# Two-layer network: differential and cross attention, state-space scan, gated feed-forward

A Trainium2 kernel in raw Bass, and a series of changes to it. Each change is traced through the code, then its result is given.

The kernel runs two layers over 256 rows of width 1024, each layer a `Fori` trip on every engine. Weights stream in units through a ring of four slots, are split into high and low parts, and feed the projections on the tensor engine. `layer_plan` attaches smaller steps to the units, and each engine's `step` emits only its own share of a step, so attention, convolution and scan work runs between weight units. These steps share the banks `S[0]` to `S[3]`, handed out by `take` and given back through `side_free`. Counting semaphores and drains order everything else, including the `RF` and `RB` row buffers of the scan.

## The inputs

The reference program's inputs, by name, type and shape:

~~~text
x: float32 [1, 256, 1024]
mem: float32 [1, 256, 1024]
mix_norm_g: float32 [2, 1024]
w_in: float32 [2, 1024, 12352]
da_lambda_q1: float32 [2, 64]
da_lambda_k1: float32 [2, 64]
da_lambda_q2: float32 [2, 64]
da_lambda_k2: float32 [2, 64]
da_subln_g: float32 [2, 128]
ssm_conv_w: float32 [2, 5, 3072]
ssm_conv_b: float32 [2, 3072]
ssm_dt_bias: float32 [2, 2, 32]
ssm_A_log: float32 [2, 2, 32]
ssm_D: float32 [2, 32]
ssm_norm_g: float32 [2, 2048]
mem_norm_g: float32 [2, 1024]
w_mem_kv: float32 [2, 1024, 2048]
w_branch: float32 [2, 4096, 1024]
w_out: float32 [2, 1024, 1024]
ffn_norm_g: float32 [2, 1024]
w_ffn_in: float32 [2, 1024, 5632]
w_ffn_out: float32 [2, 2816, 1024]
final_norm_g: float32 [1024]
~~~

## The kernel

This version passes the check below. Parts that the changes do not touch are left out, as marked.

~~~python
import math
from contextlib import ExitStack
import concourse.bass as bass
from concourse import mybir
F32 = mybir.dt.float32
F32R = mybir.dt.float32r
BF16 = mybir.dt.bfloat16
U32 = mybir.dt.uint32
ACT = mybir.ActivationFunctionType
ALU = mybir.AluOpType
AX = mybir.AxisListType
P = 128
D = 1024
T = 256
NT = T // P
KT = D // P
DEPTH = 2
EPS = 1e-6
HEADS, HALF = 8, 4
DH = 64
XH = 4
SH, SG = 32, 4
HPG = SH // SG
INNER = 2 * D
CONV = 5
FFN = 2816
FT = FFN // P
DA_Q, DA_K, DA_V = 0, D, 2 * D
# ... lines 29 to 33 left out
CONV_T = (INNER + 2 * SG * P) // P
RING = 4
LOOKAHEAD = 3
UT = 2
UC = 512
def lambda_init(layer):
    return 0.8 - 0.6 * math.exp(-0.3 * layer)
def slope(head):
    return 2.0 ** (-(head + 1))
def layer_groups():
# ... lines 44 to 59 left out
GROUPS = layer_groups()
FIRST_UNIT = [sum(x[2] for x in GROUPS[:i]) for i in range(len(GROUPS))]
UNITS = sum(x[2] for x in GROUPS)
NGROUPS = len(GROUPS)
UNIT_GROUP = [i for i, x in enumerate(GROUPS) for _ in range(x[2])]
assert UNITS % RING == 0 and NGROUPS % 2 == 0
GI = {(x[0], x[1]): i for i, x in enumerate(GROUPS)}
N_FFN = FT // 2
FFN_FIRST = 1
FFN_LOOP = (N_FFN - 2) // 2
def layer_plan():
    after = {}
    def put(u, *step):
        after.setdefault(u, []).append(step)
# ... lines 74 to 82 left out
        put(u + 4 + 3 * h, "xa_values", h)
    put(u + 6, "dt_sums", 0)
    put(u + 7, "cs_turn", 0)
    put(u + 9, "cs_base", 0)
    u = FIRST_UNIT[GI["q", 1]]
    for h in range(HEADS):
        at = u + (1 + 3 * h if h < HALF else 4 * h)
        put(at, "da_scores", h)
        put(at + 2, "da_combine", h)
        put(at + 3 + (h >= HALF), "da_turn", h)
        put(at + 4 + (h >= HALF), "da_values", h)
    put(u + 15, "da_norm", 0)
    put(u + 17, "da_out", 0)
    put(u + 19, "da_out", 1)
    put(u + 34, "da_norm", 1)
    put(u + 37, "da_out", 2)
    put(u + 39, "da_out", 3)
    u = FIRST_UNIT[GI["xbc", 0]]
    for b in range(CONV_T // 4):
        put(u + 4 * b + 4, "conv", 2 * b)
        put(u + 4 * b + 5, "conv", 2 * b + 1)
        put(u + 4 * b + 6, "conv_silu", b)
        if b < INNER // P // 4:
            put(u + 4 * b + 9, "xs_turn", 2 * b)
            put(u + 4 * b + 10, "xs_turn", 2 * b + 1)
    u = FIRST_UNIT[GI["z", 0]]
    ticks = SG * NT * 4
    start, per = u + 5, 1.28
    put(u + 3, "cb_diag", 0)
    put(u + 4, "d_gain", 0)
    for q in range(0, ticks, 2):
        put(start + int(per * q) - 4, "rows", q // 2)
        put(start + int(per * q) - 2, "diff", q // 2)
        put(start + int(per * q) - 1, "decay_exp", q // 2)
    for g in range(SG):
        put(start + int(per * 8 * g) - 2, "cb", g)
    for q in range(ticks + 3):
        at = start + int(per * q)
        if q % 4 == 1 and q > 1:
            put(at, "off", q // 4 - 1)
        if q < ticks:
            if q % 4 == 2:
                put(at, "scale", q // 4)
            if q % 2 == 1:
                put(at, "decay", q // 2)
        if q >= 3 and q % 2 == 1:
            put(at, "diag", q // 2 - 1)
        if q >= 6 and q % 4 == 2:
            put(at, "assemble", q // 4 - 1)
            if q in (18, 34):
                put(at + 1, "ssm_norm", q // 32)
        if q in (23, 24, 27, 28):
            put(at, "ssm_out", (23, 24, 27, 28).index(q))
    for r in range(4):
        put(at + 3 + r, "ssm_out", 4 + r)
    put(FIRST_UNIT[GI["gate1", 1]] + 1, "mrg_turn", 0)
# ... lines 139 to 150 left out
AFTER = layer_plan()
def pool_splits(u):
    u %= UNITS
    mixing = FIRST_UNIT[GI["q", 0]] <= u < FIRST_UNIT[GI["gate1", 1]]
    return u % 2 == 1 and not mixing
SIDE_USES = [18, 17, 33, 36]
PAR_LOADS, ROW_LOADS = 7, 7
def build(nc, x, mem, mix_norm_g, w_in, lq1, lk1, lq2, lk2, subln_g, conv_w, conv_b, dt_bias, A_log, D_skip,
# ... lines 159 to 161 left out
    with ctx:
        def sb(name, cols, dtype=F32):
            return ctx.enter_context(nc.sbuf_tensor(name, [P, cols], dtype))
        def sem(name):
            return ctx.enter_context(nc.semaphore(name))
# ... lines 167 to 174 left out
        par, lp = sb("par", 3 * P), sb("lp", 192)
        rows, lrow = sb("rows", 2 * 160), sb("lrow", 160)
        dist = sb("dist", NT * T, BF16)
        ident = sb("ident", P)
        upR, loR, onesR = (sb(n, P, F32R) for n in ("upR", "loR", "onesR"))
        cboff_t = sb("cboff", T)
        cs_rows = nc.dram_tensor("cs_rows", (NT, 2 * SH, P), F32, kind="Internal").ap()
        small = sb("small", 96)
        junk = sb("junk", UC, BF16)
        def v3(ap, n):
            return ap.rearrange("p (a b) -> p a b", a=n)
        xN = v3(xN_t[:, :], NT)
        hH, hL = v3(hH_t[:, :], KT), v3(hL_t[:, :], KT)
        actH, actL = v3(actH_t[:, :], 32), v3(actL_t[:, :], 32)
        raw = raw_t[:, :].rearrange("p (s k c) -> p s k c", s=RING, k=UT)
        wH = wH_t[:, :].rearrange("p (s k c) -> p s k c", s=RING, k=UT)
        wL = wL_t[:, :].rearrange("p (s k c) -> p s k c", s=RING, k=UT)
        DA_A, SSM_A, XA_A, MEM_A, MRG_A = 0, 8, 24, 22, 0
        mkT, mvN, xqT = v3(regA[:, 0:2048], KT), v3(regA[:, 2048:4096], NT), v3(regA[:, 4096:6144], KT)
# ... lines 194 to 207 left out
        RF = [v3(scr[:, at:at + 512], 4) for at in (0, 512)]
        RB = [v3(scr[:, at:at + 512], 4) for at in (1024, 1536, 2048, 4096, 4608)]
# ... lines 210 to 237 left out
        PS = [ctx.enter_context(nc.psum_tensor(f"PS{i}", [P, 1024], F32)) for i in range(2)]
        S = [ctx.enter_context(nc.psum_tensor(f"S{i}", [P, 512], F32)) for i in range(4)]
# ... lines 240 to 263 left out
            "conv_done", "silu_done", "xs_turned", "xs_ready"))
        dt_abs, dt_exp, dt_u1, dt_ln, a_ready, cs_done, cs_sub, cs_exp, dt_ready = (sem(n) for n in (
            "dt_abs", "dt_exp", "dt_u1", "dt_ln", "a_ready", "cs_done", "cs_sub", "cs_exp", "dt_ready"))
        cb_done, cb_ready, diff_done, exp_done, m_done, diag_done = (sem("ssm_" + n) for n in (
            "cb", "cb_ready", "diff", "exp", "m", "diag"))
        rowf_in = [sem(f"rowf_in{b}") for b in range(len(RF))]
        rowb_in = [sem(f"rowb_in{b}") for b in range(len(RB))]
        cst_turned, cst_copied, cst_stored, log_done = (sem(n) for n in (
            "cst_turned", "cst_copied", "cst_stored", "dt_log"))
        prod_done, cbdiag_done, dgain_done = sem("cb_prod"), sem("cb_diag"), sem("d_gain")
        xw_done, off_done, xsd_done, y_done, st_done, sd_done, n_done, yt_done, g_done, gh_done, ssm_y = (
            sem("ssm_" + n) for n in ("xw", "off", "xsd", "y", "st", "sd", "n", "yt", "g", "gh", "out"))
        sg_used, br_done = sem("sg_used"), sem("br_done")
        mrg_sum, mrg_turned, mrg_h, mrg_ready = (sem("mrg_" + n) for n in ("sum", "turned", "h", "ready"))
        gate_scaled, gate_done, up_done, hid_h, hid_ready = (sem(n) for n in (
            "gate_scaled", "gate_done", "up_done", "hid_h", "hid_ready"))
        fin_in, fin_sq, fin_sum, fin_std, fin_done = (sem("fin_" + n) for n in ("in", "sq", "sum", "std", "done"))
        w_in_v = w_in.rearrange("l (k p) c -> l p k c", p=P)
        w_kv_v = w_mem_kv.rearrange("l (k p) c -> l p k c", p=P)
# ... lines 283 to 286 left out
        def cols(view, lay, k, col, n=UC):
            return view[lay, :, k:k + UT, col:col + n]
# ... lines 289 to 305 left out
        def use(lay, u):
            return lay * (UNITS // RING) + u // RING
        def used_after(lay, g):
            return lay * (NGROUPS // 2) + g // 2 + 2
        def wait_full(eng, lay, g, extra=0):
            u = FIRST_UNIT[g] + GROUPS[g][2] - 1
            eng.wait_ge(unit_used[u % RING], use(lay, u) + extra + 2)
        def wait_evacuated(eng, lay, kind, b):
            g = GI[kind, b]
            eng.wait_ge(psum_free[g % 2], used_after(lay, g))
# ... lines 316 to 330 left out
        def hidden_tiles(i, c):
            return bass.ds((4 * i + 2 * (FFN_FIRST + c // 4)) * T, 2 * T)
        def tick(i):
            return i // 4, i // 2 % 2, i % 2
        def landed(lay, i, bufs):
            return 16 * (len(range(i % len(bufs), 4 * SG, len(bufs))) * lay + i // len(bufs) + 1)
        block = ctx.enter_context(nc.Block())
        @block.sync
        def _(sp):
            def load_mem():
                for t in range(NT):
                    sp.dma_start(memN[:, t, :], mem[0, P * t:P * (t + 1), :]).then_inc(mem_in[t], 16)
            load_mem()
            sp.dma_start(prm[0:120, 0:DEPTH, :], conv_w.rearrange("l t (c q) -> (t c) l q", q=P)).then_inc(par_in, 16)
            sp.dma_start(prm[120:128, 0:DEPTH, :], mem_norm_g.rearrange("l (c q) -> c l q", q=P)
                         ).then_inc(par_in, 16)
            at = 0
            for v in (conv_b, mix_norm_g, ffn_norm_g, ssm_norm_g):
                src = v.rearrange("l (c q) -> (l c) q", q=P)
                sp.dma_start(prm[at:at + src.shape[0], 2, :], src).then_inc(par_in, 16)
                at += src.shape[0]
            sp.dma_start(prm[112:114, 2, :], subln_g).then_inc(par_in, 16)
            def load(lay, u, extra=0, col=None):
                slot = u % RING
# ... lines 355 to 357 left out
                kind, b = GROUPS[g][:2]
                sp.wait_ge(l_done[slot], n + 1)
                sp.sem_inc(sp_pace, 1)
                if kind == "ffn":
# ... lines 362 to 366 left out
                elif kind == "dt":
                    dst = raw[:, slot].rearrange("p k c -> p (k c)")[:, 0:256].rearrange("p (k c) -> p k c", k=4)
                    sp.dma_start(dst, w_in_v[lay, :, 4 * c:4 * c + 4, DT0:DT0 + 64]).then_inc(raw_in[slot], 32)
                else:
                    src = unit_source(1 - lay if u >= UNITS else lay, g, c)
                    sp.dma_start(raw[:, slot], src).then_inc(raw_in[slot], 32)
            for u in range(LOOKAHEAD):
                load(0, u)
            with sp.Fori(0, DEPTH) as lay:
                def ffn_loads(g):
                    u0 = FIRST_UNIT[g]
                    with sp.Fori(0, FFN_LOOP) as i:
                        for c in range(8):
                            load(lay, u0 + c + LOOKAHEAD, 2 * i, FFN_FIRST + 2 * i + (c + LOOKAHEAD) // 4)
                def step(lay, kind, i):
                    if kind == "mem_load":
                        sp.wait_ge(y_done, 8 * lay + 8)
                        sp.sem_inc(sp_pace, 1)
                        load_mem()
                    elif kind == "rows":
                        g, c, hf = tick(i)
                        if i == 0:
                            sp.wait_ge(cst_stored, 16 * lay + 16)
                            sp.wait_ge(da_pv, HEADS * lay + HEADS)
                        elif i >= len(RF):
                            sp.wait_ge(diff_done, 16 * lay + i - len(RF) + 1)
                        if i == 3:
                            sp.wait_ge(conv_done, 6 * lay + 6)
                        elif i >= len(RB):
                            sp.wait_ge(diag_done, 16 * lay + i - len(RB) + 1)
                        sp.sem_inc(sp_pace, 1)
                        q = slice(HPG * g + 4 * hf, HPG * g + 4 * hf + 4)
                        sp.dma_start(RF[i % len(RF)], cs_rows[c, q, :].partition_broadcast(P)
                                     ).then_inc(rowf_in[i % len(RF)], 16)
                        q = slice(SH + HPG * g + 4 * hf, SH + HPG * g + 4 * hf + 4)
                        sp.dma_start(RB[i % len(RB)], cs_rows[c, q, :].partition_broadcast(P)
                                     ).then_inc(rowb_in[i % len(RB)], 16)
                each_step(lambda u, g, c: load(lay, u + LOOKAHEAD), lambda g: None, lambda *s: step(lay, *s), ffn_loads)
            sp.wait_ge(hid_ready, N_FFN * DEPTH)
            sp.dma_start(gB, final_norm_g.partition_broadcast(P)).then_inc(fin_in, 16)
            for t in range(NT):
                sp.wait_ge(fin_done, t + 1)
                sp.dma_start(out[0, P * t:P * (t + 1), :], xN[:, t, :]).then_inc(stored, 16)
            sp.wait_ge(stored, 32)
        @block.tensor
        def _(pe):
            side = [0, 0, 0, 0]
            def take(lay, bank):
                pe.wait_ge(side_free[bank], lay * side_uses[bank] + side[bank] + 1)
                side[bank] += 1
            def mm(o, l, r, first, last):
                return nc.tensor.matmul(o, l, r, start=first, stop=last, skip_group_check=True)
            def turn(dst, src):
                for k in range(2):
                    for t in range(NT):
                        at = T * k + P * t
                        ins = nc.tensor.transpose(dst[:, at:at + P], src(t, k), ident[:, :])
                return ins
            def mem_turn(n, b):
                take(0 if n is None else n, b)
                pe.wait_ge(mem_scaled, 1 if n is None else n + 2)
                turn(S[b], lambda t, k: memN[:, t, P * (2 * b + k):P * (2 * b + k + 1)]).then_inc(mem_turned, 1)
            pe.wait_ge(ident_ready, 1)
# ... lines 430 to 437 left out
            def operand(kind):
                if kind in ("mk", "mv"):
                    return actH, actL, MEM_A
                if kind.startswith("br"):
                    return actH, actL, {"br0": DA_A, "br1": SSM_A, "br2": XA_A}[kind]
                if kind == "out":
                    return actH, actL, MRG_A
                if kind == "down":
                    return actH, actL, 0
                return hH, hL, 0
# ... lines 448 to 507 left out
            def step(lay, kind, i):
# ... lines 509 to 540 left out
                elif kind == "xa_turn":
                    take(lay, 2)
                    pe.wait_ge(xa_p, XH * lay + i + 1)
                    for k in range(2):
                        for t in range(NT):
                            ins = nc.tensor.transpose(S[2][:, T * k + P * t:T * k + P * (t + 1)],
                                                      sc[i % 2][:, T * t + P * k:T * t + P * (k + 1)], ident[:, :])
                    ins.then_inc(xa_turned, 1)
                elif kind == "xa_values":
                    take(lay, 3)
                    pe.wait_ge(xa_copied, XH * lay + i + 1)
                    for e in range(2):
                        for k in range(2):
                            ins = mm(S[3][:, T * e:T * (e + 1)],
                                     mvN[:, k, T * i + P * e:T * i + P * (e + 1)], attT[:, k, :], k == 0, k == 1)
                    ins.then_inc(xa_pv, 1)
                elif kind == "da_scores":
                    half, j = i // HALF, i % HALF
                    if j == 0:
                        wait_evacuated(pe, lay, "k", half)
                        wait_evacuated(pe, lay, "v", half)
                    for m in range(2):
                        take(lay, m)
                        r = slice(DH * m, DH * (m + 1))
                        for t in range(NT):
                            ins = mm(S[m][:, T * t:T * (t + 1)], qT[half][r, j, P * t:P * (t + 1)],
                                     kT[half][r, j, :], True, True)
                    ins.then_inc(da_sc, 1)
                elif kind == "da_turn":
                    take(lay, 2)
                    pe.wait_ge(da_att, HEADS * lay + i + 1)
                    for k in range(2):
                        for t in range(NT):
                            ins = nc.tensor.transpose(S[2][:, T * k + P * t:T * k + P * (t + 1)],
                                                      sc[i % 2][:, T * t + P * k:T * t + P * (k + 1)], ident[:, :])
                    ins.then_inc(da_turned, 1)
                elif kind == "da_values":
                    half, j = i // HALF, i % HALF
                    take(lay, 2)
                    pe.wait_ge(da_copied, HEADS * lay + i + 1)
                    for t in range(NT):
                        for k in range(2):
# ... lines 583 to 601 left out
                elif kind == "dt_sums":
# ... lines 603 to 610 left out
                    mm(S[0][:, P:2 * P], onesR[:, :], aH_t[:, :], True, False)
                    mm(S[0][:, P:2 * P], onesR[:, :], aL_t[:, :], False, True).then_inc(cs_done, 1)
                elif kind == "cs_turn":
                    take(lay, 1)
                    pe.wait_ge(cs_sub, lay + 1)
                    nc.tensor.transpose(S[1][:, 0:P], cs, ident[:, :]).then_inc(cst_turned, 1)
                elif kind == "cb_diag":
                    take(lay, 2)
# ... lines 619 to 657 left out
            def ffn_units(lay, g):
                u0 = FIRST_UNIT[g]
                with pe.Fori(0, FFN_LOOP) as i:
                    for c in range(8):
                        unit(lay, u0 + c, g + c // 4, c % 4, 2 * i, i)
# ... lines 663 to 669 left out
        def _(act):
# ... lines 671 to 680 left out
            def split_h(lay, u, extra=0):
                slot = u % RING
                n = use(lay, u) + extra
                act.wait_ge(raw_in[slot], 32 * (n + 1))
                act.wait_ge(unit_used[slot], n + 1)
                if GROUPS[UNIT_GROUP[u % UNITS]][0] == "dt":
                    q = slice(0, 256)
                else:
                    q = slice(0, UT * UC)
                nc.scalar.copy(wH[:, slot].rearrange("p k c -> p (k c)")[:, q],
                               raw[:, slot].rearrange("p k c -> p (k c)")[:, q]).then_inc(h_done[slot], 1)
            def evac(lay, g, extra=0):
# ... lines 693 to 706 left out
                elif kind == "xbc":
                    wait_full(act, lay, g)
                    if b == 0:
                        act.wait_ge(da_copied, HEADS * lay + 1)
                    else:
                        act.wait_ge(conv_done, 6 * lay + b)
# ... lines 713 to 717 left out
                elif kind.startswith("gate"):
                    wait_full(act, lay, g)
                    before = sum(x[0].startswith("br") for x in GROUPS[:g])
                    if before:
                        act.wait_ge(sg_used, 6 * lay + before)
                    nc.scalar.activation(sg, src[:, :], ACT.Tanh, scale=0.5).then_inc(psum_free[pair], 1)
            def layout_of(kind):
                return "N" if kind in ("mv", "v") else "T"
            def hidden(lay, g, tile, extra=0):
                n = N_FFN * lay + (g - GI["ffn", 0]) + 2 * extra
                act.wait_ge(gate_scaled, n + 1)
                nc.scalar.activation(sg[:, 0:512], sg[:, 0:512], ACT.Silu).then_inc(gate_done, 1)
                act.wait_ge(up_done, n + 1)
                nc.scalar.copy(actH_t[:, tile], hid).then_inc(hid_h, 1)
            def mem_stats(n):
                if n is None:
                    act.wait_ge(ident_ready, 1)
                for t in range(NT):
                    act.wait_ge(mem_in[t], 16 if n is None else 16 * (n + 2))
                    nc.scalar.activation(mtmp[:, D * t:D * (t + 1)], memN[:, t, :], ACT.Square,
                                         accum_out=ms[:, t:t + 1])
# ... lines 739 to 744 left out
                else:
                    act.drain()
                nc.scalar.activation(mr, ms, ACT.Sqrt, bias=eps, scale=1.0 / D).then_inc(mem_std, 1)
            def mem_high(n, b):
                act.wait_ge(mem_g, b + 1 if n is None else 4 * n + 4 + b + 1)
                nc.scalar.copy(actH[:, MEM_A + 2 * b:MEM_A + 2 * b + 2, :], v3(mtmp[:, 512 * b:512 * (b + 1)], 2)
                               ).then_inc(mem_h, 1)
            def square_half(h):
                for t in range(NT):
                    nc.scalar.activation(squares[2 * h + t], xN[:, t, UC * h:UC * (h + 1)], ACT.Square,
                                         accum_out=xss[:, 2 * h + t:2 * h + t + 1])
                return act.drain()
            def high_turned(b, gain):
                for k in range(2):
                    ins = nc.scalar.activation(hH[:, 2 * b + k, :], S[b][:, T * k:T * (k + 1)], ACT.Copy,
                                               scale=gain[:, 2 * b + k:2 * b + k + 1])
                return ins
            def step(lay, kind, i):
                if kind == "norm_square":
                    for h in range(2):
                        act.wait_ge(x_half, 4 * lay + 1 + h)
                        done = square_half(h)
                    done.then_inc(sq_done, 1)
                elif kind == "norm_sum":
                    act.wait_ge(sum_done, lay + 1)
                    nc.scalar.activation(xsum, xsum, ACT.Sqrt, bias=eps, scale=1.0 / D).then_inc(std_done, 1)
                elif kind == "norm_turn":
                    act.wait_ge(h_turned, 4 * lay + i + 1)
                    high_turned(i, p_mix).then_inc(hh_done, 1)
                elif kind == "mrg_turn":
                    for b in range(2 * i, 2 * i + 2):
                        act.wait_ge(mrg_turned, 4 * lay + b + 1)
                        nc.scalar.activation(actH[:, MRG_A + 2 * b:MRG_A + 2 * b + 2, :], v3(S[b][:, :], 2),
                                             ACT.Copy, scale=0.5).then_inc(mrg_h, 1)
                elif kind == "ffn_input":
                    for b in range(2 * i, 2 * i + 2):
                        act.wait_ge(f_turned, 4 * lay + b + 1)
                        high_turned(b, p_ffn).then_inc(f_high, 1)
                    square_half(i).then_inc(f_sq, 1)
                elif kind == "ffn_sum":
                    act.wait_ge(f_sum, lay + 1)
                    nc.scalar.activation(xsum, xsum, ACT.Sqrt, bias=eps, scale=1.0 / D).then_inc(f_std, 1)
                elif kind == "mem_scale":
                    mem_stats(lay)
                elif kind == "mem_split":
                    mem_high(lay, i)
                elif kind == "xa_scores":
                    b = i % 2
                    act.wait_ge(xa_max, XH * lay + i + 1)
                    for t in range(NT):
                        ins = nc.scalar.activation(sc[b][:, T * t:T * (t + 1)], S[b][:, T * t:T * (t + 1)], ACT.Exp,
                                                   bias=nmx[b][:, t:t + 1], scale=1.0 / 16.0,
                                                   accum_out=sm[b][:, t:t + 1])
                    ins.then_inc(side_free[b], 1)
                    act.drain().then_inc(xa_exp, 1)
                elif kind == "xa_turn":
                    act.wait_ge(xa_turned, XH * lay + i + 1)
                    nc.scalar.copy(attT, v3(S[2][:, :], 2)).then_inc(side_free[2], 1)
                    act.drain().then_inc(xa_copied, 1)
                elif kind == "xa_values":
                    act.wait_ge(xa_pv, XH * lay + i + 1)
                    nc.scalar.copy(actH[:, XA_A + 2 * i:XA_A + 2 * i + 2, :], v3(S[3][:, :], 2)).then_inc(xa_h, 1)
                elif kind == "da_scores":
                    b = i % 2
                    act.wait_ge(da_max, HEADS * lay + i + 1)
                    for q in range(4):
                        v = sc[b][:, T * q:T * (q + 1)]
                        nc.scalar.activation(v, v, ACT.Exp, bias=nmx[b][:, q:q + 1], scale=0.125,
                                             accum_out=sm[b][:, q:q + 1])
                    act.drain().then_inc(da_exp, 1)
                elif kind == "da_turn":
                    act.wait_ge(da_turned, HEADS * lay + i + 1)
                    nc.scalar.copy(attT, v3(S[2][:, :], 2)).then_inc(side_free[2], 1)
                    act.drain().then_inc(da_copied, 1)
                elif kind == "da_values":
                    j = i % HALF
                    act.wait_ge(da_pv, HEADS * lay + i + 1)
                    if j == 0 and i > 0:
                        act.wait_ge(da_yt, 4 * lay + 2)
                    for t in range(NT):
                        ins = nc.scalar.activation(yN[:, NT * j + t, :], S[2][:, P * t:P * (t + 1)], ACT.Copy,
                                                   scale=rs[i % 2][:, t:t + 1])
                    ins.then_inc(side_free[2], 1)
                    act.drain()
                    for t in range(NT):
# ... lines 830 to 832 left out
                elif kind == "da_norm":
                    nc.scalar.activation(sr, ss, ACT.Sqrt, bias=eps, scale=1.0 / P).then_inc(da_sd, 1)
                elif kind == "da_out":
                    act.wait_ge(da_yt, 4 * lay + i + 1)
                    t0 = DA_A + 2 * i
                    nc.scalar.activation(actH[:, t0:t0 + 2, :], v3(S[3][:, :], 2), ACT.Copy,
                                         scale=p_sub).then_inc(da_h, 1)
                elif kind == "conv_silu":
                    act.wait_ge(conv_done, 6 * lay + i + 1)
                    nc.scalar.activation(cacc[i % 2], cacc[i % 2], ACT.Silu)
                    act.drain().then_inc(silu_done, 1)
                elif kind == "xs_turn":
                    b, t = i // 2, i % 2
                    act.wait_ge(xs_turned, 8 * lay + i + 1)
                    nc.scalar.copy(xsN[:, t, UC * b:UC * (b + 1)], S[3][:, :]).then_inc(side_free[3], 1)
                    act.drain().then_inc(xs_ready, 1)
                elif kind == "dt":
                    act.wait_ge(dt_abs, lay + 1)
                    nc.scalar.activation(dt_e, dt_e, ACT.Exp, scale=-1.0).then_inc(dt_exp, 1)
                    act.wait_ge(dt_u1, lay + 1)
                    nc.scalar.activation(dt_l, dt_u, ACT.Ln).then_inc(dt_ln, 1)
                elif kind == "dt_sums":
                    act.wait_ge(cs_sub, lay + 1)
                    nc.scalar.activation(eo, cs, ACT.Exp)
                    nc.scalar.activation(wgt, wgt, ACT.Exp).then_inc(cs_exp, 1)
                    nc.scalar.activation(lnd, lnd, ACT.Ln).then_inc(log_done, 1)
                elif kind == "cs_turn":
                    act.wait_ge(cst_turned, lay + 1)
                    nc.scalar.copy(csT, S[1][:, 0:P]).then_inc(side_free[1], 1)
                    act.drain().then_inc(cst_copied, 1)
                    act.wait_ge(cst_copied, lay + 1)
# ... lines 864 to 869 left out
                elif kind == "decay_exp":
                    act.wait_ge(diff_done, 16 * lay + i + 1)
                    nc.scalar.activation(RB[i % len(RB)], RB[i % len(RB)], ACT.Exp).then_inc(exp_done, 1)
                elif kind == "assemble":
# ... lines 874 to 891 left out
                def unit(u, g, c):
                    split_h(lay, u + LOOKAHEAD)
                def group_end(g):
                    kind, b = GROUPS[g][:2]
                    if kind == "ffn":
                        hidden(lay, g, slice(2 * b * T, (2 * b + 2) * T))
                    else:
                        evac(lay, g)
                    if kind == "dt":
                        step(lay, "dt", b)
                def ffn_loop(g):
                    u0 = FIRST_UNIT[g]
                    with act.Fori(0, FFN_LOOP) as i:
                        for c in range(8):
                            split_h(lay, u0 + c + LOOKAHEAD, 2 * i)
                            if c % 4 == 3:
                                hidden(lay, g + c // 4, hidden_tiles(i, c), i)
# ... lines 909 to 945 left out
            def step(lay, kind, i):
                if kind == "scale":
                    g, c = i // 2, i % 2
                    if i == 0:
                        pool.wait_ge(xs_ready, 8 * lay + 8)
                        pool.wait_ge(dt_ready, lay + 1)
                        pool.wait_ge(conv_done, 6 * lay + 6)
                    else:
                        pool.wait_ge(off_done, 8 * lay + i)
                    q = 64 * (1 - c) + SH * (1 - c) + HPG * g
                    nc.gpsimd.tensor_tensor(v3(xw, HPG), v3(xsN[:, 1 - c, UC * g:UC * (g + 1)], HPG),
                                            wgt[:, q:q + HPG].unsqueeze(2).broadcast_to([P, HPG, DH]),
                                            ALU.mult).then_inc(xw_done, 1)
                elif kind == "off":
                    g, c = i // 2, i % 2
                    if i == 0:
                        pool.wait_ge(dgain_done, lay + 1)
                    else:
                        pool.wait_ge(y_done, 8 * lay + i)
                    nc.gpsimd.tensor_tensor(v3(xsd, HPG), v3(xsN[:, c, UC * g:UC * (g + 1)], HPG),
                                            dgain[:, SH * c + HPG * g:SH * c + HPG * (g + 1)].unsqueeze(2)
                                            .broadcast_to([P, HPG, DH]),
                                            ALU.mult).then_inc(xsd_done, 1)
# ... lines 969 to 971 left out
                def ffn_loop(g):
                    u0 = FIRST_UNIT[g]
                    with pool.Fori(0, FFN_LOOP) as i:
                        for c in range(8):
                            split_l(lay, u0 + c + LOOKAHEAD, 2 * i)
                def group_end(g):
                    kind, b = GROUPS[g][:2]
                    if kind == "br2":
                        pool.wait_ge(br_done, 2 * lay + b + 1)
                        q = mrg[:, :, UC * b:UC * (b + 1)]
                        nc.gpsimd.tensor_tensor(q, q, v3(sg, NT), ALU.add)
                        pool.drain().then_inc(sg_used, 1)
                each_step(lambda u, g, c: split_l(lay, u + LOOKAHEAD), group_end, lambda *s: step(lay, *s), ffn_loop)
        @block.vector
        def _(dve):
# ... lines 987 to 1003 left out
            def low(out_l, full, high, scale=None):
                if scale is None:
                    return v.tensor_tensor(out_l, full, high.bitcast(F32), ALU.subtract)
                return v.scalar_tensor_tensor(out_l, full, scale, high.bitcast(F32), ALU.mult, ALU.subtract)
            def gains(g, n, width):
                return g.unsqueeze(2).broadcast_to([P, n, width])
# ... lines 1010 to 1020 left out
            def mem_scale(n):
                dve.wait_ge(mem_std, 1 if n is None else n + 2)
                v.reciprocal(mr, mr)
                dve.drain()
                for t in range(NT):
                    v.tensor_scalar(memN[:, t, :], memN[:, t, :], mr[:, t:t + 1], None, ALU.mult)
                dve.drain().then_inc(mem_scaled, 1)
            def mem_split(n, b, g):
                at = b + 1 if n is None else 4 * n + 4 + b + 1
                part = v3(mtmp[:, 512 * b:512 * (b + 1)], 2)
                dve.wait_ge(mem_turned, at)
                v.tensor_tensor(part, v3(S[b][:, :], 2), gains(g[:, 2 * b:2 * b + 2], 2, T), ALU.mult
                                ).then_inc(side_free[b], 1)
                dve.drain().then_inc(mem_g, 1)
                dve.wait_ge(mem_h, at)
                q = slice(MEM_A + 2 * b, MEM_A + 2 * b + 2)
                low(actL[:, q, :], part, actH[:, q, :]).then_inc(mem_ready, 1)
# ... lines 1038 to 1107 left out
            def sum_halves(done):
                v.tensor_tensor(xsum, xss[:, 0:2], xss[:, 2:4], ALU.add)
                dve.drain().then_inc(done, 1)
            def low_turned(b, gain, ready):
                for k in range(2):
                    q = 2 * b + k
                    ins = low(hL[:, q, :], S[b][:, T * k:T * (k + 1)], hH[:, q, :], gain[:, q:q + 1])
                ins.then_inc(side_free[b], 1)
                dve.drain().then_inc(ready, 1)
            def step(lay, kind, i):
# ... lines 1118 to 1130 left out
                elif kind == "mrg_turn":
                    for b in range(2 * i, 2 * i + 2):
                        q = slice(MRG_A + 2 * b, MRG_A + 2 * b + 2)
                        dve.wait_ge(mrg_h, 4 * lay + b + 1)
                        low(actL[:, q, :], v3(S[b][:, :], 2), actH[:, q, :], 0.5).then_inc(side_free[b], 1)
                        dve.drain().then_inc(mrg_ready, 1)
                elif kind == "ffn_input":
# ... lines 1138 to 1153 left out
                elif kind == "xa_scores":
                    b = i % 2
                    dve.wait_ge(xa_sc, XH * lay + i + 1)
                    v.tensor_reduce(mx[b][:, 0:2], v3(S[b][:, :], 2), AX.X, ALU.max)
                    dve.drain()
                    v.tensor_scalar(nmx[b][:, 0:2], mx[b][:, 0:2], -1.0 / 16.0, None, ALU.mult).then_inc(xa_max, 1)
                    dve.wait_ge(xa_exp, XH * lay + i + 1)
                    v.reciprocal(rs[b][:, 0:2], sm[b][:, 0:2])
                    dve.drain()
# ... lines 1163 to 1165 left out
                    dve.drain().then_inc(xa_p, 1)
                elif kind == "xa_values":
                    dve.wait_ge(xa_h, XH * lay + i + 1)
                    q = slice(XA_A + 2 * i, XA_A + 2 * i + 2)
                    low(actL[:, q, :], v3(S[3][:, :], 2), actH[:, q, :]).then_inc(side_free[3], 1)
                    dve.drain().then_inc(xa_y, 1)
                elif kind == "da_scores":
                    b = i % 2
                    dve.wait_ge(da_sc, HEADS * lay + i + 1)
                    if i >= 2:
                        dve.wait_ge(da_turned, HEADS * lay + i - 1)
                    else:
                        dve.wait_ge(xa_turned, XH * lay + XH)
                    for m in range(2):
                        v.scalar_tensor_tensor(sc[b][:, 512 * m:512 * (m + 1)], dist[:, :], -8.0 * slope(i),
                                               S[m][:, :], ALU.mult, ALU.add).then_inc(side_free[m], 1)
                    dve.drain()
                    v.tensor_reduce(mx[b], v3(sc[b], 4), AX.X, ALU.max)
                    dve.drain()
                    v.tensor_scalar(nmx[b], mx[b], -0.125, None, ALU.mult).then_inc(da_max, 1)
                elif kind == "da_combine":
                    b = i % 2
                    dve.wait_ge(da_exp, HEADS * lay + i + 1)
                    v.reciprocal(rs[b], sm[b])
                    dve.drain()
                    v.scalar_tensor_tensor(nl[b], rs[b][:, 2:4], p_nlam, sm[b][:, 0:2], ALU.mult, ALU.mult)
                    dve.drain()
# ... lines 1193 to 1202 left out
                elif kind == "da_out":
                    dve.wait_ge(da_h, 4 * lay + i + 1)
                    q = slice(DA_A + 2 * i, DA_A + 2 * i + 2)
                    low(actL[:, q, :], v3(S[3][:, :], 2), actH[:, q, :], p_sub).then_inc(side_free[3], 1)
                    dve.drain().then_inc(da_y, 1)
                elif kind == "conv":
# ... lines 1209 to 1227 left out
                elif kind == "dt_sums":
# ... lines 1229 to 1231 left out
                    dve.drain()
                    v.tensor_tensor(wgt, S[0][:, P:2 * P], cs, ALU.subtract).then_inc(side_free[0], 1)
                    dve.drain().then_inc(cs_sub, 1)
                    dve.wait_ge(cs_exp, lay + 1)
                    v.tensor_tensor(wgt, wgt, dtv, ALU.mult).then_inc(dt_ready, 1)
                elif kind == "cs_base":
                    dve.wait_ge(log_done, lay + 1)
                    dve.wait_ge(cst_turned, lay + 1)
                    v.tensor_tensor(cs, cs, lnd, ALU.subtract)
                    dve.drain()
                elif kind == "cb_diag":
                    dve.wait_ge(silu_done, 6 * lay + 6)
                    dve.wait_ge(da_yt, 4 * lay + 4)
                    v.tensor_tensor(cbprod, BT, CT, ALU.mult).then_inc(prod_done, 1)
                elif kind == "d_gain":
                    dve.wait_ge(cbdiag_done, lay + 1)
                    for c in range(NT):
                        q = 2 * SH * c + SH
                        ins = v.tensor_tensor(v3(dgain[:, SH * c:SH * (c + 1)], SG), v3(dtv[:, q:q + SH], SG),
                                              gains(S[2][:, SG * c:SG * (c + 1)], SG, HPG), ALU.mult)
                    ins.then_inc(side_free[2], 1)
                    dve.drain()
                    v.tensor_tensor(v3(dgain, NT), v3(dgain, NT), r_D.unsqueeze(1).broadcast_to([P, NT, SH]),
                                    ALU.add).then_inc(dgain_done, 1)
                elif kind == "diff":
                    g, c, hf = tick(i)
                    at = HPG * g + 4 * hf
                    f, b = RF[i % len(RF)], RB[i % len(RB)]
                    for d, (side, row, bufs) in enumerate(((f, rowf_in, RF), (b, rowb_in, RB))):
                        q = 2 * SH * c + SH * d + at
                        dve.wait_ge(row[i % len(bufs)], landed(lay, i, bufs))
                        v.tensor_tensor(side, side, gains(cs[:, q:q + 4], 4, P), ALU.subtract)
                    dve.drain()
                    v.copy_predicated(b, upR[:, :].bitcast(U32).unsqueeze(1).broadcast_to([P, 4, P]), f)
                    dve.drain().then_inc(diff_done, 1)
                elif kind == "decay":
                    g, c, hf = tick(i)
# ... lines 1269 to 1274 left out
                    if i % 4 == 3:
                        ins.then_inc(side_free[g % 2], 1)
                    dve.drain().then_inc(m_done, 1)
                elif kind == "assemble":
# ... lines 1279 to 1282 left out
                    v.tensor_tensor(v3(ytmp, HPG), v3(S[3][:, :], HPG), gains(eo[:, q:q + HPG], HPG, DH), ALU.mult)
                    dve.drain().then_inc(side_free[3], 1)
                    dve.wait_ge(diag_done, 16 * lay + 2 * i + 2)
                    v.tensor_tensor(ytmp, ytmp, S[2][:, :], ALU.add)
                    dve.drain().then_inc(side_free[2], 1)
                    dve.wait_ge(xsd_done, 8 * lay + i + 1)
                    v.tensor_tensor(ytmp, ytmp, xsd, ALU.add)
# ... lines 1290 to 1348 left out
                def unit(u, g, c):
                    if u == FIRST_UNIT[GI["q", 0]]:
                        v.memset(cin[:, :, 0:2], 0.0)
                        v.memset(cin[:, :, 2 + T:4 + T], 0.0)
                    split_l(lay, u + LOOKAHEAD)
                def group_end(g):
                    kind, b = GROUPS[g][:2]
                    if kind == "ffn":
                        if b == 0:
                            dve.wait_ge(f_row, lay + 1)
                            v.tensor_copy(rstd, S[0][:, 0:T]).then_inc(side_free[0], 1)
                            dve.drain()
                        hidden(lay, g, slice(2 * b * T, (2 * b + 2) * T))
                    else:
                        evac(lay, g)
                def ffn_loop(g):
                    u0 = FIRST_UNIT[g]
                    with dve.Fori(0, FFN_LOOP) as i:
                        for c in range(8):
                            split_l(lay, u0 + c + LOOKAHEAD, 2 * i)
                            if c % 4 == 3:
                                hidden(lay, g + c // 4, hidden_tiles(i, c), i)
# ... lines 1371 to 1380 left out
_INS = ["x", "mem", "mix_norm_g", "w_in", "da_lambda_q1", "da_lambda_k1", "da_lambda_q2", "da_lambda_k2",
        "da_subln_g", "ssm_conv_w", "ssm_conv_b", "ssm_dt_bias", "ssm_A_log", "ssm_D", "ssm_norm_g", "mem_norm_g",
        "w_mem_kv", "w_branch", "w_out", "ffn_norm_g", "w_ffn_in", "w_ffn_out", "final_norm_g"]
def kernel(**inputs):
# ... lines 1385 to 1390 left out
    for name in _INS:
        a = _np.ascontiguousarray(inputs[name])
        arrays[f"in_{name}_dram"] = a
        args.append(nc.dram_tensor(f"in_{name}_dram", a.shape, _mybir.dt.from_np(a.dtype), kind="ExternalInput").ap())
    o = nc.dram_tensor("out_0_dram", (1, T, D), _mybir.dt.float32, kind="ExternalOutput").ap()
# ... lines 1396 to 1399 left out
~~~

## The check

Each version is built for the chip and then run in the instruction-level simulator with its race detector on. The run must end, and the outputs must be finite and agree with the reference within bounds. A version can fail by a data race (a PSUM bank conflict among them), a semaphore race, a deadlock, NaN or inf, wrong values, a read of memory that it has not written, or a refusal by the build. The simulator fills memory that was never written with NaN and refuses most reads of bytes that still belong to an earlier tile.

## Change 1, to the kernel above

This one passes the check and is taken as given; some later changes start from it.

~~~diff
--- before.py
+++ after.py
@@ -107,9 +107,10 @@
             put(u + 4 * b + 10, "xs_turn", 2 * b + 1)
     u = FIRST_UNIT[GI["z", 0]]
     ticks = SG * NT * 4
-    start, per = u + 5, 1.28
-    put(u + 3, "cb_diag", 0)
-    put(u + 4, "d_gain", 0)
+    start, per = u + 6, 1.28
+    put(u + 4, "cb_prod", 0)
+    put(u + 5, "cb_diag", 0)
+    put(u + 7, "d_gain", 0)
     for q in range(0, ticks, 2):
         put(start + int(per * q) - 4, "rows", q // 2)
         put(start + int(per * q) - 2, "diff", q // 2)
~~~

## Change 2, on top of change 1

~~~diff
--- before.py
+++ after.py
@@ -89,8 +89,8 @@
         at = u + (1 + 3 * h if h < HALF else 4 * h)
         put(at, "da_scores", h)
         put(at + 2, "da_combine", h)
-        put(at + 3 + (h >= HALF), "da_turn", h)
-        put(at + 4 + (h >= HALF), "da_values", h)
+        put(at + 4 + (h >= HALF), "da_turn", h)
+        put(at + 5 + (h >= HALF), "da_values", h)
     put(u + 15, "da_norm", 0)
     put(u + 17, "da_out", 0)
     put(u + 19, "da_out", 1)
@@ -182,6 +182,7 @@
         cs_rows = nc.dram_tensor("cs_rows", (NT, 2 * SH, P), F32, kind="Internal").ap()
         small = sb("small", 96)
         junk = sb("junk", UC, BF16)
+        slopes = sb("slopes", 2 * P, BF16)
         def v3(ap, n):
             return ap.rearrange("p (a b) -> p a b", a=n)
         xN = v3(xN_t[:, :], NT)
@@ -271,6 +272,7 @@
         rowb_in = [sem(f"rowb_in{b}") for b in range(len(RB))]
         cst_turned, cst_copied, cst_stored, log_done = (sem(n) for n in (
             "cst_turned", "cst_copied", "cst_stored", "dt_log"))
+        slope_ready = sem("slope_ready")
         prod_done, cbdiag_done, dgain_done = sem("cb_prod"), sem("cb_diag"), sem("d_gain")
         xw_done, off_done, xsd_done, y_done, st_done, sd_done, n_done, yt_done, g_done, gh_done, ssm_y = (
             sem("ssm_" + n) for n in ("xw", "off", "xsd", "y", "st", "sd", "n", "yt", "g", "gh", "out"))
@@ -760,6 +762,9 @@
                     ins = nc.scalar.activation(hH[:, 2 * b + k, :], S[b][:, T * k:T * (k + 1)], ACT.Copy,
                                                scale=gain[:, 2 * b + k:2 * b + k + 1])
                 return ins
+            def slope_tile(i):
+                nc.scalar.activation(slopes[:, P * (i % 2):P * (i % 2 + 1)], ident[:, :], ACT.Copy,
+                                     scale=-8.0 * slope(i)).then_inc(slope_ready, 1)
             def step(lay, kind, i):
                 if kind == "norm_square":
                     for h in range(2):
@@ -790,6 +795,9 @@
                 elif kind == "mem_split":
                     mem_high(lay, i)
                 elif kind == "xa_scores":
+                    if i == 0:
+                        slope_tile(0)
+                        slope_tile(1)
                     b = i % 2
                     act.wait_ge(xa_max, XH * lay + i + 1)
                     for t in range(NT):
@@ -807,11 +815,20 @@
                     nc.scalar.copy(actH[:, XA_A + 2 * i:XA_A + 2 * i + 2, :], v3(S[3][:, :], 2)).then_inc(xa_h, 1)
                 elif kind == "da_scores":
                     b = i % 2
+                    if i >= 2:
+                        act.wait_ge(da_turned, HEADS * lay + i - 1)
+                    else:
+                        act.wait_ge(xa_turned, XH * lay + XH)
                     act.wait_ge(da_max, HEADS * lay + i + 1)
                     for q in range(4):
-                        v = sc[b][:, T * q:T * (q + 1)]
-                        nc.scalar.activation(v, v, ACT.Exp, bias=nmx[b][:, q:q + 1], scale=0.125,
-                                             accum_out=sm[b][:, q:q + 1])
+                        ins = nc.scalar.activation(sc[b][:, T * q:T * (q + 1)],
+                                                   S[q // 2][:, T * (q % 2):T * (q % 2 + 1)], ACT.Exp,
+                                                   bias=nmx[b][:, q:q + 1], scale=0.125,
+                                                   accum_out=sm[b][:, q:q + 1])
+                        if q % 2 == 1:
+                            ins.then_inc(side_free[q // 2], 1)
+                    if i + 2 < HEADS:
+                        slope_tile(i + 2)
                     act.drain().then_inc(da_exp, 1)
                 elif kind == "da_turn":
                     act.wait_ge(da_turned, HEADS * lay + i + 1)
@@ -1173,15 +1190,8 @@
                 elif kind == "da_scores":
                     b = i % 2
                     dve.wait_ge(da_sc, HEADS * lay + i + 1)
-                    if i >= 2:
-                        dve.wait_ge(da_turned, HEADS * lay + i - 1)
-                    else:
-                        dve.wait_ge(xa_turned, XH * lay + XH)
                     for m in range(2):
-                        v.scalar_tensor_tensor(sc[b][:, 512 * m:512 * (m + 1)], dist[:, :], -8.0 * slope(i),
-                                               S[m][:, :], ALU.mult, ALU.add).then_inc(side_free[m], 1)
-                    dve.drain()
-                    v.tensor_reduce(mx[b], v3(sc[b], 4), AX.X, ALU.max)
+                        v.tensor_reduce(mx[b][:, 2 * m:2 * m + 2], v3(S[m][:, :], 2), AX.X, ALU.max)
                     dve.drain()
                     v.tensor_scalar(nmx[b], mx[b], -0.125, None, ALU.mult).then_inc(da_max, 1)
                 elif kind == "da_combine":
@@ -1240,7 +1250,7 @@
                     dve.wait_ge(cst_turned, lay + 1)
                     v.tensor_tensor(cs, cs, lnd, ALU.subtract)
                     dve.drain()
-                elif kind == "cb_diag":
+                elif kind == "cb_prod":
                     dve.wait_ge(silu_done, 6 * lay + 6)
                     dve.wait_ge(da_yt, 4 * lay + 4)
                     v.tensor_tensor(cbprod, BT, CT, ALU.mult).then_inc(prod_done, 1)
~~~

The change delays "da_turn" and "da_values", fills `slopes` on the scalar engine, takes the score maximum and exponential directly from `S`, and moves the vector product to "cb_prod". Two things are to be checked: whether `S[m]` holds the scores with their `dist` term when they are read, and whether `side_free[0]` and `side_free[1]` are released only after both engines have read the banks.

The tensor engine's score line is unchanged: `mm` into `S[m][:, T * t:T * (t + 1)]` with operands `qT` and `kT` and flags `True, True`, so each half is overwritten with the plain product. The removed vector line was the one that multiplied `dist[:, :]` by `-8.0 * slope(i)` and added it. The scalar engine fills `slopes`, yet the score matmuls take no operand from it.

Vector's maximum and the scalar engine's `ACT.Exp` now both read `S`, which lacks the distance term. With `scale=0.125` the exponent loses 0.5 times `dist` in head 0 and 2^-8 times `dist` in head 7. Subtracting `nmx` removes one number per row, not a 512-column tile, so normalising cannot restore it.

The releases are in order. Vector reduces both banks and drains before `da_max`. The scalar engine waits for that, reads each bank twice, and increments `side_free[q // 2]` on the second read, once per take. "cb_prod" is planned at `u + 4`, before "cb_diag". Every wait is met, and the attention weights are wrong.

Verdict: it gives wrong values.

Result: the version gave wrong values.

~~~text
output 0 (1, 256, 1024): relative error 6.962e-01 (under 2e-2 is asked for); farthest at (0, 16, 338): 61.28528594970703 for -25.210853576660156
~~~

## Change 3, to the kernel above

~~~diff
--- before.py
+++ after.py
@@ -111,9 +111,8 @@
     put(u + 3, "cb_diag", 0)
     put(u + 4, "d_gain", 0)
     for q in range(0, ticks, 2):
-        put(start + int(per * q) - 4, "rows", q // 2)
-        put(start + int(per * q) - 2, "diff", q // 2)
-        put(start + int(per * q) - 1, "decay_exp", q // 2)
+        put(start + int(per * q) - 6, "rows", q // 2)
+        put(start + int(per * q) - 3, "diff", q // 2)
     for g in range(SG):
         put(start + int(per * 8 * g) - 2, "cb", g)
     for q in range(ticks + 3):
~~~

The change plans "rows" two units earlier and "diff" one unit earlier, and takes the "decay_exp" entries out of that loop. Two things are to be checked: whether the waits of the earlier "rows" steps can be met while the sync engine also issues the weight loads in order, and whether each `RB` tile is exponentiated and `exp_done` reaches the counts its waiters need.

"rows" `i` now sits at `start + int(2.56 * i) - 6`. It needs "diff" `i - 2` and, from 5 on, "diag" `i - 5`. For `i` equal to 5 these are units `start + 6`, `start + 4` and `start + 3`. Both sources are planned earlier than the row load, and the sync engine runs three units ahead with weights, so the new positions close no circle by themselves.

`exp_done` is incremented in the "decay_exp" branch, and the plan no longer holds its sixteen entries. No `RB` tile is exponentiated and the count stays 0. The tile passes from the scalar engine to vector's "decay" by that count, and "decay" 0 is at `start + 1`. Vector stops there with "diff" 0 and 1 done, so `diff_done` is 2.

"decay" 0 never raises `m_done`, so the tensor engine stands at "diag" 0. "diff" 2, at `start + 2`, is behind the stopped step. "rows" 4 asks for `diff_done` at 3, so the sync engine stops and later weight loads are not issued. The scalar engine's `split_h` then waits on `raw_in`. All are held by a count that nothing raises.

Verdict: it deadlocks.

Result: the version deadlocked.

~~~text
DeadlockException: Deadlock detected!
simulate(): machine quiescent with 43 timeline(s) still parked — deadlock:
  core 0 I-4260: parked on DeviceAcquire { device: Engine { engine: PE, component: WAIT_STAGE }, role: OTHER, parts: DeviceParts { mask: 65535, mode: 0 } }
  core 0 I-4260: parked on SemWait { wait: SyncWait { sync_type: semaphore, id: 196, ant_name: Some("ssm_m"), wait_mode: sem_ge_reg, wait_value: None, wait_reg: Some("PE_tmp_4257") }, receive_overhead_ns: 29 }
  core 0 I-4261: parked on DeviceAcquire { device: Engine { engine: PE, component: WAIT_STAGE }, role: OTHER, parts: DeviceParts { mask: 65535, mode: 0 } }
  core 0 I-4262: parked on DeviceAcquire { device: Engine { engine: PE, component: WAIT_STAGE }, role: OTHER, parts: DeviceParts { mask: 65535, mode: 0 } }
[cut]
~~~

## Change 4, on top of change 1

~~~diff
--- before.py
+++ after.py
@@ -89,8 +89,8 @@
         at = u + (1 + 3 * h if h < HALF else 4 * h)
         put(at, "da_scores", h)
         put(at + 2, "da_combine", h)
-        put(at + 3 + (h >= HALF), "da_turn", h)
-        put(at + 4 + (h >= HALF), "da_values", h)
+        put(at + 4 + (h >= HALF), "da_turn", h)
+        put(at + 5 + (h >= HALF), "da_values", h)
     put(u + 15, "da_norm", 0)
     put(u + 17, "da_out", 0)
     put(u + 19, "da_out", 1)
@@ -182,6 +182,7 @@
         cs_rows = nc.dram_tensor("cs_rows", (NT, 2 * SH, P), F32, kind="Internal").ap()
         small = sb("small", 96)
         junk = sb("junk", UC, BF16)
+        slopes = sb("slopes", 2 * P, BF16)
         def v3(ap, n):
             return ap.rearrange("p (a b) -> p a b", a=n)
         xN = v3(xN_t[:, :], NT)
@@ -271,6 +272,7 @@
         rowb_in = [sem(f"rowb_in{b}") for b in range(len(RB))]
         cst_turned, cst_copied, cst_stored, log_done = (sem(n) for n in (
             "cst_turned", "cst_copied", "cst_stored", "dt_log"))
+        slope_ready = sem("slope_ready")
         prod_done, cbdiag_done, dgain_done = sem("cb_prod"), sem("cb_diag"), sem("d_gain")
         xw_done, off_done, xsd_done, y_done, st_done, sd_done, n_done, yt_done, g_done, gh_done, ssm_y = (
             sem("ssm_" + n) for n in ("xw", "off", "xsd", "y", "st", "sd", "n", "yt", "g", "gh", "out"))
@@ -562,10 +564,13 @@
                         wait_evacuated(pe, lay, "v", half)
                     for m in range(2):
                         take(lay, m)
+                        if m == 0:
+                            pe.wait_ge(slope_ready, HEADS * lay + i + 1)
+                        mm(S[m][:, :], slopes[:, P * (i % 2):P * (i % 2 + 1)], dist[:, :], True, False)
                         r = slice(DH * m, DH * (m + 1))
                         for t in range(NT):
                             ins = mm(S[m][:, T * t:T * (t + 1)], qT[half][r, j, P * t:P * (t + 1)],
-                                     kT[half][r, j, :], True, True)
+                                     kT[half][r, j, :], False, True)
                     ins.then_inc(da_sc, 1)
                 elif kind == "da_turn":
                     take(lay, 2)
@@ -760,6 +765,9 @@
                     ins = nc.scalar.activation(hH[:, 2 * b + k, :], S[b][:, T * k:T * (k + 1)], ACT.Copy,
                                                scale=gain[:, 2 * b + k:2 * b + k + 1])
                 return ins
+            def slope_tile(i):
+                nc.scalar.activation(slopes[:, P * (i % 2):P * (i % 2 + 1)], ident[:, :], ACT.Copy,
+                                     scale=-8.0 * slope(i)).then_inc(slope_ready, 1)
             def step(lay, kind, i):
                 if kind == "norm_square":
                     for h in range(2):
@@ -790,6 +798,9 @@
                 elif kind == "mem_split":
                     mem_high(lay, i)
                 elif kind == "xa_scores":
+                    if i == 0:
+                        slope_tile(0)
+                        slope_tile(1)
                     b = i % 2
                     act.wait_ge(xa_max, XH * lay + i + 1)
                     for t in range(NT):
@@ -807,11 +818,20 @@
                     nc.scalar.copy(actH[:, XA_A + 2 * i:XA_A + 2 * i + 2, :], v3(S[3][:, :], 2)).then_inc(xa_h, 1)
                 elif kind == "da_scores":
                     b = i % 2
+                    if i >= 2:
+                        act.wait_ge(da_turned, HEADS * lay + i - 1)
+                    else:
+                        act.wait_ge(xa_turned, XH * lay + XH)
                     act.wait_ge(da_max, HEADS * lay + i + 1)
                     for q in range(4):
-                        v = sc[b][:, T * q:T * (q + 1)]
-                        nc.scalar.activation(v, v, ACT.Exp, bias=nmx[b][:, q:q + 1], scale=0.125,
-                                             accum_out=sm[b][:, q:q + 1])
+                        ins = nc.scalar.activation(sc[b][:, T * q:T * (q + 1)],
+                                                   S[q // 2][:, T * (q % 2):T * (q % 2 + 1)], ACT.Exp,
+                                                   bias=nmx[b][:, q:q + 1], scale=0.125,
+                                                   accum_out=sm[b][:, q:q + 1])
+                        if q % 2 == 1:
+                            ins.then_inc(side_free[q // 2], 1)
+                    if i + 2 < HEADS:
+                        slope_tile(i + 2)
                     act.drain().then_inc(da_exp, 1)
                 elif kind == "da_turn":
                     act.wait_ge(da_turned, HEADS * lay + i + 1)
~~~

The change adds the distance bias to `S[m]` by a matmul with `slopes`, has the scalar engine exponentiate from `S` into `sc` and release the banks, and delays "da_turn" and "da_values". Two things are to be checked: whether each take of `S[0]` and `S[1]` is matched by one `side_free` release after the last read, and whether `nmx` is the maximum of the values exponentiated.

For each head `take` waits for one more count of `side_free[0]` and of `side_free[1]`. Vector's "da_scores" still reads `S[m]` and ends that read with `.then_inc(side_free[m], 1)`. The scalar engine now reads the same banks and increments again at `q` equal to 1 and 3. Eight heads give sixteen releases for eight takes.

Vector's release precedes `da_max`, and the scalar engine reads `S[0]` only after `da_max`. So head 1's `take(lay, 0)` is met by vector's release of head 0. `slope_ready` is also met, since `slope_tile(1)` ran in "xa_scores" 0. "da_scores" 1 is at `u + 4` and the delayed "da_turn" 0 at `u + 5`, so its `da_att` wait comes too late. Head 1's bias matmul writes `S[0]` while the scalar engine still reads head 0's scores there. The Trainium skill's page "PSUM — Partial Sum Buffer" calls this a bank collision, which the chip does not arbitrate.

`nmx` comes from `sc`, to which vector adds the bias a second time, so it is not the maximum of what is exponentiated. That shift cancels in normalising; the collision is met first.

Verdict: it fails with a data race.

Result: the version failed with a data race.

~~~text
PsumBankConflict: PSUM bank conflict (core 0): PE WRITE(S0) and the earlier Activation READ(S0) both use PSUM bank 4, partitions 0-31, and nothing orders them: the earlier instruction is Activation instruction #109 and engine PE is only synchronized with Activation instructions through #107. Two engines may not access one 2048-byte PSUM bank within the same 32-partition quadrant at the same time, reads included and whether or not their bytes overlap (here partitions 0-127 on Activation and 0-127 on PE): the bank is one single-ported RAM per partition and the hardware does not arbitrate. On trn2 the NEFF runs to completion and NRT reports TRAINIUM_NC_ERROR_TYPE_PSUM_COLLISION (NRT_EXEC_COMPLETED_WITH_ERR, code 1004), a colliding read can return corrupted data and a colliding Activation or DVE write is mostly dropped; measured for every pairing of a PE write, an Activation read or write and a DVE read or write in one block, clean across quadrants and across banks. Order the two with a semaphore wait, or put them on different banks. (neuron-cc's scheduler fences such pairs, in a pass concourse does not run; Tile serializes the accesses to each PSUM bank.)
[cut]
~~~
